# A change to a kernel

A Trainium2 kernel in raw Bass. Each change is traced through the code before it is run; then its result is given, and at the end why.

## The inputs

From the reference program:

~~~python
D_MODEL = 1024
BATCH = 1
SEQ = 256
DEPTH = 2
N_MIXERS = 2
HEAD_DIM = 64
N_HEADS = D_MODEL // HEAD_DIM
N_RWKV = (DEPTH + 1) // 2
N_MOBA = DEPTH // 2
DECAY_LORA = max(32, int(round(1.8 * D_MODEL ** 0.5 / 32)) * 32)
AAA_LORA = max(32, int(round(1.8 * D_MODEL ** 0.5 / 32)) * 32)
GATE_LORA = max(32, int(round(0.6 * D_MODEL ** 0.8 / 32)) * 32)
GN_EPS = HEAD_DIM * 1e-5
MOBA_BLOCK = 256
MOBA_TOPK = 3
Q_CHUNK = 128
ROPE_THETA = 10000.0
D_FF = -(-8 * D_MODEL // (3 * 256)) * 256
ALPHA = (2 * DEPTH) ** 0.25
BETA = (8 * DEPTH) ** -0.25
LN_EPS = 1e-5
DEPTH_2 = 1
N_MEM = 256
CONV_CH = D_MODEL
CONV_WIDTH = 31
N_HEADS_2 = 8
HEAD_DIM_2 = D_MODEL // N_HEADS_2
ATTN_W = N_HEADS_2 * HEAD_DIM_2
IDX_HEADS = 8
IDX_DIM = 64
TOPK_MAX = 256
Q_BLOCK = 128
X_HEADS = 4
X_HEAD_DIM = 128
X_W = X_HEADS * X_HEAD_DIM
D_FF_2 = 4 * D_MODEL
EPS = 1e-6
IN_SIZES = (CONV_CH, CONV_CH, ATTN_W, ATTN_W, ATTN_W, IDX_HEADS * IDX_DIM, IDX_DIM, IDX_HEADS, D_MODEL, D_MODEL)
def setup_inputs(seed=0):
    out = dict(first_inputs(seed))
    for name, value in second_inputs(seed + 1).items():
        if name != "x":
            out[name + "_2"] = value
    return out
def setup_inputs(seed=0):
    import zlib
    import numpy as np
    out = dict(_drawn_inputs(seed))
    spreads = {}
    factors = {'rwkv_w1': 5.401,
     'rwkv_w2': 5.311,
     'rwkv_a0': 4.056,
     'rwkv_k_k': 5.147,
     'rwkv_k_a': 3.688,
     'rwkv_gn_g': 3.933,
     'rwkv_gn_b': 6.626,
     'norm_mix_g_2': 3.373,
     'b_gate_2': 8.0,
     'conv_b_2': 3.853,
     'conv_ln_g_2': 7.099,
     'conv_ln_b_2': 7.965,
     'norm_x_g_2': 8.0,
     'norm_mem_g_2': 8.0,
     'norm_ffn_g_2': 9.617,
     'norm_final_g_2': 8.093}
    for name, (base, spread) in spreads.items():
        noise = np.random.default_rng([zlib.crc32(name.encode()), seed]).standard_normal(out[name].shape)
        drawn = base * np.exp(spread * noise) if base else spread * noise
        out[name] = __import__('jax').numpy.asarray(drawn.astype(out[name].dtype))
    for name, factor in factors.items():
        out[name] = (out[name] * factor).astype(out[name].dtype)
    return out
~~~

## The kernel

This version passes the check below. Parts that the changes do not touch are left out, as marked.

~~~python
from contextlib import ExitStack
import numpy as np
import concourse.bass as bass
from concourse import mybir
F32 = mybir.dt.float32
F32R = mybir.dt.float32r
ALU = mybir.AluOpType
ACT = mybir.ActivationFunctionType
AX = mybir.AxisListType.X
C = 1024
T = 256
KT = 8
# ... lines 13 to 49 left out
    same = (p // 64) == (f // 64)
# ... lines 51 to 66 left out
        self.engine, self.sem, self.n = engine, sem, 0
# ... lines 68 to 115 left out
def build(nc, a, out):
    ctx = ExitStack()
    with ctx:
# ... lines 119 to 121 left out
        Hb = ctx.enter_context(nc.sbuf_tensor("Hb", [128, 2048], F32))
        with nc.sbuf_tensor("SL", [128, 2048], F32R) as SL, nc.sbuf_tensor("XH", [128, 2048], F32R) as XH:
# ... lines 124 to 127 left out
        VX = ctx.enter_context(nc.sbuf_tensor("VX", [128, 2, 512], F32))
        ST = ctx.enter_context(nc.sbuf_tensor("ST", [128, 512], F32))
        HV = ctx.enter_context(nc.sbuf_tensor("HV", [128, 32], F32))
        with nc.sbuf_tensor("PA", [128, NPA], F32) as PA:
# ... lines 132 to 137 left out
        with nc.sbuf_tensor("PF", [128, 2048], F32) as PF, nc.sbuf_tensor("HH", [128, 2, 512], F32R) as HH, \
                nc.sbuf_tensor("HL", [128, 2, 512], F32R) as HL:
            pass
        with nc.sbuf_tensor("PK", [128, 6384], F32), nc.sbuf_tensor("KL", [128, 2048], F32R) as KL:
            pass
        PH = ctx.enter_context(nc.sbuf_tensor("PH", [128, NPA - NLOW], F32))
        PS = [ctx.enter_context(nc.psum_tensor(f"PS{i}", [128, 512], F32)) for i in range(8)]
        def sem(n):
            return ctx.enter_context(nc.semaphore(n))
# ... lines 147 to 155 left out
        s_kq, s_nm, s_nr, s_rs_, s_gr, s_gk = (sem(n) for n in ("k_sq", "k_norm_mm", "k_norm", "r_out", "r_decayed", "k_decayed"))
        s_ks, s_yp, s_bm, s_bv = (sem(n) for n in ("k_scaled", "rk_out", "bonus_mm", "bonus_out"))
# ... lines 158 to 160 left out
        s_rh, s_rr, s_sv, s_sa, s_st, s_ss = (sem(n) for n in ("rhs_mm", "rhs", "solve_mm", "solved", "state_mm", "state"))
        s_ou, s_yy, s_zero = sem("y_mm"), sem("y_out"), sem("zeroed")
# ... lines 163 to 211 left out
        VV = take(2048).rearrange("p (t c) -> p t c", t=2)
        YY = take(2048).rearrange("p (t c) -> p t c", t=2)
        SG = take(512).rearrange("p (m t) -> p m t", m=2)
        AR = take(4096).rearrange("p (m c s t) -> p m c s t", m=8, c=2, s=2)
        BE = take(2048).rearrange("p (m t) -> p m t", m=8)
        KA = take(2048).rearrange("p (m t) -> p m t", m=8)
        DX = take(8)
        take = area(PA, 0)
        BV = PA[:, NLOW - 2048:NLOW].rearrange("p (t c) -> p t c", t=2)
        XX = take(2048).rearrange("p (k t) -> p k t", k=8)
        XM = [take(2048).rearrange("p (k t) -> p k t", k=8) for _ in range(2)]
        P2 = take(2048)
        TW = take(256)
        TA = take(256)
        cs = take(516).rearrange("p (a t) -> p a t", t=129)
        sg, aa0, aa1, qq, kS1 = (take(512) for _ in range(5))
        kS0, rS0, kk0 = (PA[:, 12288 + 512 * n:12800 + 512 * n] for n in range(3))
        take = area(PA, NLOW + 2048)
        EE2 = [take(516).rearrange("p (a t) -> p a t", t=129) for _ in range(2)]
        EI0 = take(512)
        take = area(PA, NLOW + 12808)
        EI1, rS1 = take(512), take(512)
        EI2, kS2, rS2, kk2 = (EI0, EI1), (kS0, kS1), (rS0, rS1), (kk0, PA[:, 0:512])
        RN, POW = ST[:, 192:200], ST[:, 184:192]
        NS = [[Xb[:, 0:432], Xb[:, 432:864], Xb[:, 864:1232], Xb[:, 1232:1664], Hb[:, 0:496]],
              [PA[:, 8192 + o:8192 + o + n] for o, n in ((0, 432), (432, 432), (864, 368), (1232, 432), (1664, 496))]]
        TD = [Hb[:, 512:1024], PA[:, 10368:10880]]
        DB = [v3(Hb[:, 1024:1280], 16), v3(PA[:, 10880:11136], 16)]
        PR = [Hb[:, 1280:1536], PA[:, 11136:11392]]
        XC = [v3(Hb[:, 1792:2048], 16), v3(PA[:, 11392:11648], 16)]
        ROWS = [(14, 13, 12, 11, 10, 9), (8, 7, 6), (5, 4), (3, 2), (1, 0)]
        MEM = PA[:, NPA - 2048:NPA].rearrange("p (t c) -> p t c", t=2)
        MT = PA[:, NPA - 4096:NPA - 2048].rearrange("p (k t) -> p k t", k=8)
        MSQ = PA[:, NPA - 4096:NPA - 2048].rearrange("p (t c) -> p t c", t=2)
        MEM_OUT = [KX[:, u, :] for u in range(4)] + [VX[:, u % 2, 256 * (u // 2):256 * (u // 2) + 256] for u in range(4)]
        MEM_AT = [PS[5][:, 0:256], PS[4][:, 0:256]] * 4
        w2v, a2v = P2[0:64, 0:1024], P2[64:128, 0:1024]
        mid, nmid, em = ST[:, 32:36], ST[:, 36:40], ST[:, 40:44]
        take = area(PA, 0)
        AT = take(8192).rearrange("p (i s t) -> p i s t", i=16, s=4)
        BT = KX[:, 0:2, :].rearrange("p a t -> p (a t)").rearrange("p (m n) -> p m n", m=4)
        KTt = KX[:, 2:4, :].rearrange("p a t -> p (a t)").rearrange("p (m n) -> p m n", m=4)
        RR = VX[:, 0, :].rearrange("p (g n) -> p g n", g=2)
        SS = VX[:, 1, :].rearrange("p (m e n) -> p m e n", m=4, e=2)
        SA = PA[:, NLOW + 12808:NLOW + 13832].rearrange("p (g n) -> p g n", g=4)
        GT_ = PA[:, 12288:14336].rearrange("p (t c) -> p t c", t=2)
        SQ = AR[:, 0, :, :, :].rearrange("p c s t -> p (c s t)")
        Xi = Hb[:, :].rearrange("p (g n) -> p g n", g=4)
        XZ = Sb[:, :].rearrange("p (g a n) -> p g a n", g=4, a=2)
        Xq, Zq = XZ[:, :, 0, :], XZ[:, :, 1, :]
        Wq = Xb[:, 0:1024].rearrange("p (g n) -> p g n", g=4)
        i4 = ident.unsqueeze(1).broadcast_to([128, 4, 128])
        m16 = cst('m16').unsqueeze(1).broadcast_to([128, 4, 128])
        blk = cst('blk').rearrange("p (b r) -> p b r", b=4).unsqueeze(1).broadcast_to([128, 2, 4, 16])
        eye16 = cst('eye16').unsqueeze(1).broadcast_to([128, 16, 16])
        def row_at(r):
            b = [r in rows for rows in ROWS].index(True)
            o = sum(16 * (16 - q) for q in ROWS[b] if q > r)
            return b, o, o + 16 * (16 - r)
        def lvl(l):
            off = CST['lvl'][0] + 64 * (l - 4)
            return CB[:, off:off + 64].unsqueeze(1).broadcast_to([128, 4, 64])
# ... lines 274 to 285 stand in the diff
        take = area(PH, 0)
        QQ = take(2048).rearrange("p (k t) -> p k t", k=8)
        KK = take(2048).rearrange("p (k t) -> p k t", k=8)
        V2 = take(2048).rearrange("p (t c) -> p t c", t=2)
        OT = take(2048).rearrange("p (k t) -> p k t", k=8)
        raw = [take(512) for _ in range(2)]
        rc = [take(512) for _ in range(2)]
        TMP = take(3072)
        OTf = OT.rearrange("p k t -> p (k t)")
        cosb = cst('cos').unsqueeze(1).broadcast_to([128, 2, 256])
        sinb = cst('sin').unsqueeze(1).broadcast_to([128, 2, 256])
        take = area(PH, 0)
        UB = take(8 * 286).rearrange("p (k t) -> p k t", k=8)
        CV = take(2048).rearrange("p (k t) -> p k t", k=8)
        Q3 = take(2048).rearrange("p (k t) -> p k t", k=8)
        K3 = take(2048).rearrange("p (k t) -> p k t", k=8)
        V3 = take(2048).rearrange("p (t c) -> p t c", t=2)
        GC = take(2048).rearrange("p (k t) -> p k t", k=8)
        GA = take(2048).rearrange("p (k t) -> p k t", k=8)
        TM3 = take(3072)
        WI = take(16)
        SC = take(384)
        sgb = [TM3[:, i * 512:(i + 1) * 512] for i in range(2)]
        QI = TM3[:, 1024:2048].rearrange("p (k t) -> p k t", k=4)
        KI = TM3[:, 2048:2304]
        RL = [TM3[:, 2304:2688], TM3[:, 2688:3072]]
        CVf = CV.rearrange("p k t -> p (k t)")
        cmean, crst, SQC = K3[:, 0, :], K3[:, 1, :], Q3.rearrange("p k t -> p (k t)")
        AO, MX = (XH, SL), (XH, KL)
        sp = [(0, 128), (128, 384)]
        def hp(h):
            return slice(64 * (h % 2), 64 * (h % 2) + 64)
        class Att:
# ... lines 319 to 334 left out
        A3 = Att(24, 4, lambda h: Q3[:, h, :], lambda h: KX[:, h, :], lambda h, s: VX[:, s, h * 128:h * 128 + 128],
                 lambda h: (slice(0, 128), Q3[:, h, :], True), 1, 128 ** -0.5, False, TM3, (0, 1, 2, 3, 4, 5), None)
        OUTS = {0: 0, 16: 8, 24: 16}
        def wcols(M, c0, n, k0=0, kn=8):
            src = M[k0 * 128:(k0 + kn) * 128, c0:c0 + n].rearrange("(k p) n -> p k n", p=128)
            return (lambda r: r[:, 0:kn * n].rearrange("p (k n) -> p k n", k=kn)), src
        def sync_program(d):
# ... lines 342 to 346 left out
            def gains(name, g_, b_):
                piece(name, (lambda r: r[:, 0:1024], g_.broadcast_to([128, 1024])),
                      (lambda r: r[:, 1024:2048], b_.broadcast_to([128, 1024])))
            def ffn(f, n, units, w_in, w_down):
                for j in range(n + 1):
                    if j < n:
                        for u, un in enumerate(units):
                            piece(f'f{f}{un}{j}', wcols(w_in, u * 256 * n + 256 * j, 256))
                        if j == 1 and f < 2:
                            if f == 0:
                                d.wait_ge(s_yy, 8)
                            else:
                                d.wait_ge(s_pv, 16)
                            for g_, h in ((a['lnmg'], 0), (a['lnmb'], 1)):
                                d.dma_start(GB[:, 1024 * h:1024 * h + 1024], g_[f:f + 1, :].broadcast_to([128, 1024])).then_inc(s_gb, 16)
# ... lines 362 to 442 left out
            piece('nfin', (lambda r: r[:, 0:1024], a['nfin'].broadcast_to([128, 1024])))
# ... lines 444 to 453 left out
        def act_k(k, two=None):
            h, l = two or (AH, AL)
            return h[:, k * 256:k * 256 + 256], l[:, k * 256:k * 256 + 256]
        def act_kt(k, tt, two=None):
# ... lines 458 to 460 left out
        def wsl(name, n, k, c0, c1):
            s = W[name] % NW
            return v3(WH[s], n)[:, k, c0:c1], v3(WL[s], n)[:, k, c0:c1]
        def tensor_program(e):
# ... lines 465 to 527 left out
            def memory_turn(kps):
                e.wait_ge(s_nv, 1)
                e.wait_ge(s_na, 1)
                e.wait_ge(s_yy, 4)
                for kp in kps:
                    if kp >= 2:
                        e.wait_ge(s_mte, kp - 1)
                    for m in range(2):
                        for tt in range(2):
                            k = 2 * kp + m
                            o_ = PS[2 + kp % 2][:, (2 * m + tt) * 128:(2 * m + tt + 1) * 128]
                            t = e.transpose(o_, MEM[:, tt, k * 128:(k + 1) * 128], ident)
# ... lines 540 to 546 left out
            def to_chan(name, src, banks, between=None):
                for tt in range(2):
# ... lines 549 to 558 left out
                    for k in range(8):
                        o_ = PS[banks[k // 2]][:, (2 * (k % 2) + tt) * 128:(2 * (k % 2) + tt + 1) * 128]
                        t = e.transpose(o_, src[:, tt, k * 128:(k + 1) * 128], ident)
# ... lines 562 to 583 left out
            def down(f, n, j, tt, mem_units):
# ... lines 585 to 589 left out
                for h in range(2):
                    for m in range(2):
                        c0 = m * 256 + tt * 128
                        hh = HH[:, j % 2, c0:c0 + 128], HL[:, j % 2, c0:c0 + 128]
# ... lines 594 to 678 left out
            for m, (c0, c1) in enumerate([(0, 128), (128, 160)]):
                for k in range(8):
                    if m == 0:
                        mixed(2, k)
                    t = e.matmul(PS[7 - 4 * m][0:c1 - c0, 0:256], wv[:, k, c0:c1], XM[0][:, k, :], start=k == 0, stop=k == 7)
# ... lines 684 to 697 left out
            def decay(j):
# ... lines 699 to 704 left out
                for m in range(2):
                    c0 = (2 * j + m) * 128
                    e.matmul(PS[4][:, m * 256:m * 256 + 256], w2v[:, c0:c0 + 128], TW[0:64, :], start=True, stop=True)
                    t = e.matmul(PS[5][:, m * 256:m * 256 + 256], a2v[:, c0:c0 + 128], TA[64:128, :], start=True, stop=True)
                t.then_inc(s_dz, 1)
            def bonus(j):
                e.wait_ge(s_yp, j + 1)
                if j:
                    e.wait_ge(s_bv, j)
# ... lines 714 to 718 left out
            def form(half, g, banks):
                for n in range(4):
                    c, h, m, pp = prob(half, g, n)
                    b = banks[n % len(banks)]
                    at = 16 * half + 4 * g + n
                    rhs = AR[pp, m, c, :, :].rearrange("p s t -> p (s t)")
                    if n >= len(banks) or (half == 0 and g):
                        e.wait_ge(s_at, at - len(banks) + 1)
                    e.matmul(PS[b][:, 0:256], BE[pp, m, c * 128:c * 128 + 128], rhs, start=True, stop=True)
                    e.matmul(PS[b][:, 256:512], KA[pp, m, c * 128:c * 128 + 128], rhs, start=True, stop=True).then_inc(s_fm, 1)
# ... lines 729 to 740 left out
            def block_form(half, pair):
# ... lines 742 to 744 left out
                for n in range(4):
                    for t in range(2):
                        c, h, m, pp = prob(half, pair + 2 * t, n)
                        o_ = 256 * t + 128 * (n // 2)
                        x = e.matmul(PS[2 + n % 2][:, o_:o_ + 128], BE[pp, m, c * 128:c * 128 + 128], AR[pp, m, c, 0, :],
# ... lines 750 to 764 left out
            def block_turn(half, g, b):
                e.wait_ge(s_zb, 4 * half + g + 1)
                for n in range(4):
                    ns = slice(n * 64, n * 64 + 64)
                    for q in (slice(0, 64), slice(64, 128)):
                        t = e.matmul(PS[b][q, ns], Zq[q, g, ns], ident[q, q], start=True, stop=True)
                t.then_inc(s_zt, 1)
            decay(0)
            for j in range(4):
                for n, (name, i, slot) in enumerate(((f'k{j}', 4, 0), (f'r{j}', 5, 1))):
                    e.wait_ge(*landed(name))
                    if j:
                        e.wait_ge(*((s_kq, j), (s_rs_, j))[n])
# ... lines 778 to 807 left out
            def invert_w(half, l, g):
# ... lines 809 to 817 left out
                    e.wait_ge(s_xz, at - 3)
                if g >= 2:
                    e.wait_ge(s_wt, at - 1)
                for n in range(4):
                    ns = slice(n * 64, n * 64 + 64)
                    o_ = PS[g % 2][:, ns]
                    if l < 6:
                        for q in (slice(0, 64), slice(64, 128)):
                            t = e.matmul(o_[q, :], AT[q, 4 * g + n, 0, q], Zq[q, g, ns], start=True, stop=True)
                    else:
                        t = e.matmul(o_[64:128, :], AT[0:64, 4 * g + n, 0, 64:128], Zq[0:64, g, ns], start=True, stop=True)
                t.then_inc(s_iw, 1)
            def invert_xz(half, l, g):
                bank = PS[4 + g]
                at = 12 * half + 4 * (l - 4) + g
                e.wait_ge(s_wt, at + 1)
                if l == 4:
                    e.wait_ge(s_xb, 8 if half else g + 1)
                    if half == 0 and g == 2:
                        e.wait_ge(s_bv, 4)
                for n in range(4):
                    ns = slice(n * 64, n * 64 + 64)
                    if l < 6:
                        for q in (slice(0, 64), slice(64, 128)):
                            t = e.matmul(bank[q, ns], Wq[q, g, ns], Xq[q, g, ns], start=True, stop=True)
                    else:
                        t = e.matmul(bank[0:64, ns], Wq[64:128, g, ns], Xi[64:128, g, n * 128 + 64:n * 128 + 128], start=True, stop=True)
                if l < 6:
                    for n in range(4):
                        ns, zs = slice(n * 64, n * 64 + 64), slice(256 + n * 64, 320 + n * 64)
                        for q in (slice(0, 64), slice(64, 128))[0:6 - l]:
                            t = e.matmul(bank[q, zs], Xq[q, g, ns], Wq[q, g, ns], start=True, stop=True)
                t.then_inc(s_ix, 1)
# ... lines 851 to 868 stand in the diff
                for m in range(4):
                    for e_ in range(2):
                        h = 8 * half + 2 * m + e_
                        g, n = (h % 8) // 4, h % 4
                        pp = slice(64 * e_, 64 * e_ + 64)
                        e.matmul(PS[6][pp, m * 64:m * 64 + 64], KTt[:, m, pp], VV[:, 0, h * 64:h * 64 + 64], start=True, stop=False)
                        t = e.matmul(PS[6][pp, m * 64:m * 64 + 64], BT[:, m, pp], SA[:, g, n * 64:n * 64 + 64], start=False, stop=True)
                t.then_inc(s_st, 1)
            def outputs(half, c, parts=(0, 1)):
                for gg in parts:
                    g, b = 2 * c + gg, 2 + gg
                    if c == 1:
                        e.wait_ge(s_sa, 4 * half + g + 1)
                        e.wait_ge(s_rr, 4 * half + g + 1)
# ... lines 883 to 895 stand in the diff
                    b = (4, 5, 0, 1)[2 * tt + h]
                    e.matmul(PS[b][:, :], SG[:, 0, tt * 128:tt * 128 + 128], ring('g2')[:, h * 512:h * 512 + 512], start=True, stop=False)
                    e.matmul(PS[b][:, :], SG[0:32, 1, tt * 128:tt * 128 + 128], ring('g2')[0:32, 1024 + h * 512:1536 + h * 512],
                             start=False, stop=True).then_inc(s_gt, 1)
            e.wait_ge(*landed('g2'))
            e.wait_ge(s_dt, 4)
            gates(0)
            norm_spread(3)
            e.wait_ge(s_kq, 4)
            e.wait_ge(s_rs_, 4)
            gates(1)
            e.wait_ge(s_sn, 5)
            e.wait_ge(s_gta, 2)
            for g in range(4):
                block_turn(0, g, 2 + g)
            e.wait_ge(s_gta, 4)
            e.wait_ge(s_gk, 2)
            e.wait_ge(s_xb, 2)
            for g in range(4):
                form(0, g, [0, 1, 2, 3])
            bonus(3)
            e.wait_ge(s_gk, 4)
            e.wait_ge(s_xb, 4)
            turned(0, [4, 5])
            def turn_y(part):
                for tt in range(2):
                    e.wait_ge(s_yn, 2 * part + tt + 1)
                    for k in range(4 * part, 4 * part + 4):
                        o_ = PS[k // 2][:, (2 * (k % 2) + tt) * 128:(2 * (k % 2) + tt + 1) * 128]
                        t = e.transpose(o_, YY[:, tt, k * 128:(k + 1) * 128], ident)
                        if tt and k % 2:
                            t.then_inc(s_tr, 1)
            for half in range(2):
# ... lines 929 to 958 left out
                if half == 0:
                    e.wait_ge(s_sa, 2)
                    form(1, 0, [0, 1, 5])
                e.wait_ge(s_ss, half + 1)
                e.wait_ge(s_yy, 4 * half + 2)
# ... lines 964 to 982 left out
                e.wait_ge(s_yy, 3)
# ... lines 984 to 992 left out
            e.wait_ge(s_yy, 8)
# ... lines 994 to 1206 left out
            def cross_values(i):
# ... lines 1208 to 1211 left out
                e.matmul(PS[b][:, 0:256], VX[:, 0, i * 128:i * 128 + 128], pt[:, 0:256], start=True, stop=False)
                e.matmul(PS[b][:, 0:256], VX[:, 1, i * 128:i * 128 + 128], pt[:, 256:512], start=False, stop=True).then_inc(s_pv, 1)
# ... lines 1214 to 1242 left out
        def scalar_program(s):
            own_act = Own(s, s_ao)
            hi_n = 0
            def ahead(name, n=2):
                nonlocal hi_n
                while hi_n < len(SPLIT) and RING.index(SPLIT[hi_n]) <= RING.index(name) + n:
# ... lines 1249 to 1251 left out
                    s.activation(WH[hi_n % NW], ring(SPLIT[hi_n]), ACT.Copy, bias=0.0, scale=1.0).then_inc(s_hi, 1)
# ... lines 1253 to 1255 left out
            def y_out(part):
                s.wait_ge(s_tr, 2 * part + 1)
                for m in range(2):
                    t = s.activation(XT[:, 4 * part + m, :], PS[2 * part][:, m * 256:(m + 1) * 256], ACT.Copy, bias=0.0, scale=1.0)
                t.then_inc(s_tca, 1)
                for c in (2 * part, 2 * part + 1):
                    s.wait_ge(s_tcv if c % 2 else s_tca, part + 1)
                    sl = slice(c * 512, c * 512 + 512)
                    s.activation(AH[:, sl], Xb[:, sl], ACT.Copy, bias=0.0, scale=1.0).then_inc(s_th, 1)
            def chan_out(name, dst, banks):
                n = CHAN.index(name)
                g_, b_ = GAINS[name]
                for kp in range(5):
                    if kp in (0, 2):
                        s.wait_ge(s_tr, 4 * n + kp + 1)
                        for m in range(2):
                            k = 2 * kp + m
                            pv = PS[banks[kp]][:, m * 256:(m + 1) * 256]
                            if g_ is None:
                                t = s.activation(dst[:, k, :], pv, ACT.Copy, bias=0.0, scale=1.0)
# ... lines 1276 to 1278 left out
                    if kp:
# ... lines 1280 to 1282 left out
                        s.activation(AH[:, sl], Xb[:, sl], ACT.Copy, bias=0.0, scale=1.0).then_inc(s_th, 1)
            def rounded(src, chunks, scale=1.0, into=AH):
                for c in chunks:
                    sl = slice(c * 512, c * 512 + 512)
                    s.activation(into[:, sl], src[:, sl], ACT.Copy, bias=0.0, scale=scale).then_inc(s_th, 1)
            def sqrt_table():
                s.activation(ST[:, 4:5], cst('ones')[:, 0:1], ACT.Sqrt, bias=0.0, scale=1.0)
            def square(tt, h):
                sl = slice(h * 512, h * 512 + 512)
                o_ = ST[:, 2 * tt + h:2 * tt + h + 1]
                s.activation(S1[:, tt, sl], H[:, tt, sl], ACT.Square, bias=0.0, scale=1.0, accum_out=o_).then_inc(s_sq, 1)
# ... lines 1294 to 1296 left out
            def mem_out(u):
                s.wait_ge(s_mkv, u + 1)
                s.activation(MEM_OUT[u], MEM_AT[u], ACT.Copy, bias=0.0, scale=1.0).then_inc(s_mkvo, 1)
# ... lines 1300 to 1312 left out
            def small(dst, name, banks):
                piece_done(name)
                for m, b in enumerate(banks):
                    t = s.activation(dst[:, 256 * m:256 * m + 256], PS[b][:, 256:512], ACT.Copy, bias=0.0, scale=1.0)
                t.then_inc(s_fc, 1)
            def ffn(f, gated):
                n, at = FFN_N[f], FFN_AT[f]
                for j in range(n + 1):
                    if j < n:
# ... lines 1322 to 1342 left out
                        s.activation(HH[:, j % 2, :], HTf[:, j % 2, :], ACT.Copy, bias=0.0, scale=1.0).then_inc(s_fhh, 1)
                    if j >= 1:
                        ahead(f'f{f}d{j - 1}', 1 if j == n else 2)
            def turned_heads(A, i):
                at = A.at
                if 2 <= i < A.nh + 2:
                    h = i - 2
                    s.wait_ge(s_pt, at + h + 1)
                    s.activation(A.PT[:, h % 2, 0:A.W], PS[A.banks[2 + h % 2]][:, 0:A.W], ACT.Copy, bias=0.0, scale=1.0).then_inc(s_pta, 1)
                if i >= 3:
                    h = i - 3
                    _, dst, last = A.outp(h)
                    if last:
                        s.wait_ge(s_pv, at + h + 1)
                        s.activation(dst, PS[A.banks[4 + (h // A.od) % 2]][:, 0:256], ACT.Copy, bias=0.0, scale=1.0).then_inc(s_oa, 1)
# ... lines 1358 to 1375 left out
            s.activation(TA[64:128, :], PS[6][64:128, 0:256], ACT.Copy, bias=0.0, scale=1.0).then_inc(s_low, 1)
# ... lines 1377 to 1381 left out
            for h in range(2):
                for tt in range(2):
                    s.wait_ge(s_vp, 4 * h + tt + 3)
                    s.activation(VV[:, tt, h * 512:h * 512 + 512], PS[(0, 1, 2, 4)[2 * h + tt]][:, :], ACT.Copy, bias=0.0, scale=1.0).then_inc(s_vv, 1)
# ... lines 1386 to 1398 left out
            def exps(j):
                s.wait_ge(s_mid, j + 1)
                if j >= 2:
                    s.wait_ge(s_yp, j - 1)
                    s.wait_ge(s_gk, j - 1)
# ... lines 1404 to 1408 left out
            def rows_out(half, b):
                n = sum(16 * (16 - r) for r in ROWS[b])
                s.wait_ge(s_se, 5 * half + b + 1)
                s.activation(NS[half][b], PS[2 + b % 2][:, 0:n], ACT.Copy, bias=0.0, scale=1.0).then_inc(s_sn, 1)
            def block_turned(half, g, b):
                s.wait_ge(s_zt, 4 * half + g + 1)
                s.activation(Xq[:, g, :], PS[b][:, 0:256], ACT.Copy, bias=0.0, scale=1.0).then_inc(s_xb, 1)
            decay(0)
            exps(0)
            for j in range(4):
                kS, kk, rS = kS2[j % 2], kk2[j % 2], rS2[j % 2]
                s.wait_ge(s_kr, 2 * j + 1)
                s.activation(kS, PS[0][:, :], ACT.Copy, bias=0.0, scale=1.0)
                for m in range(2):
                    sl = slice(m * 256, m * 256 + 256)
                    t = s.activation(kk[:, sl], PS[0][:, sl], ACT.Copy, bias=0.0, scale=vec('k_k', 2 * j + m))
                own_act(t)
                own_act.done()
                if j:
                    s.wait_ge(s_nb, j)
                s.activation(qq, kk, ACT.Square, bias=0.0, scale=1.0).then_inc(s_kq, 1)
                if j < 3:
                    decay(j + 1)
                    exps(j + 1)
                else:
                    for b in range(4):
                        rows_out(0, b)
                s.wait_ge(s_nr, j + 1)
                s.activation(v3(qq, 64), RN.unsqueeze(2).broadcast_to([128, 8, 64]), ACT.Copy, bias=0.0, scale=1.0).then_inc(s_nq, 1)
                s.wait_ge(s_kr, 2 * j + 2)
                if j >= 2:
                    s.wait_ge(s_bm, j - 1)
                s.activation(rS, PS[1][:, :], ACT.Copy, bias=0.0, scale=1.0).then_inc(s_rs_, 1)
            rows_out(0, 4)
            def turned(half):
                for n, dst in enumerate((BT, KTt)):
                    s.wait_ge(s_tu, 2 * half + n + 1)
                    s.activation(dst.rearrange("p m n -> p (m n)"), PS[n if half else 4 + n][:, :], ACT.Copy, bias=0.0, scale=1.0).then_inc(s_tua, 1)
            def inverted(half, l, g):
                s.wait_ge(s_ix, 12 * half + 4 * (l - 4) + g + 1)
                bank = PS[4 + g]
                if l == 6:
                    t = s.activation(v3(Xi[0:64, g, :], 128)[:, :, 64:128], v3(bank[0:64, 0:256], 64), ACT.Copy, bias=0.0, scale=1.0)
                elif l == 5:
                    s.activation(Zq[0:64, g, :], bank[0:64, 256:512], ACT.Copy, bias=0.0, scale=1.0)
                    for q in (slice(0, 64), slice(64, 128)):
                        t = s.activation(v3(Xi[q, g, :], 128)[:, :, q], v3(bank[q, 0:256], 64), ACT.Copy, bias=0.0, scale=1.0)
                else:
                    t = s.activation(XZ[:, g, :, :].rearrange("p a n -> p (a n)"), bank[:, :], ACT.Copy, bias=0.0, scale=1.0)
# ... lines 1458 to 1478 stand in the diff
            def gn_sqrt(n, c, half):
                va_ = ST[:, 136 + 16 * (2 * c + half):144 + 16 * (2 * c + half)]
                s.wait_ge(s_g3, n)
                s.activation(va_, va_, ACT.Sqrt, bias=0.0, scale=1.0).then_inc(s_g4, 1)
            s.wait_ge(s_bm, 3)
            s.wait_ge(s_gk, 3)
            for tt in range(2):
                for h in range(2):
                    s.wait_ge(s_gt, 2 * tt + h + 1)
                    s.activation(GT_[:, tt, h * 512:h * 512 + 512], PS[(4, 5, 0, 1)[2 * tt + h]][:, :], ACT.Copy, bias=0.0, scale=1.0).then_inc(s_gta, 1)
            for g in range(4):
                block_turned(0, g, 2 + g)
            turned(0)
            lower = Xi[64:128, :, :].rearrange("p g (n c) -> p (g n) c", n=4)[:, :, 0:64]
            s.activation(lower, cst('ones')[64:128, 0:64].unsqueeze(1).broadcast_to([64, 16, 64]), ACT.Copy, bias=0.0, scale=0.0)
            s.wait_ge(s_mem, 16)
            for tt in range(2):
                for h in range(2):
                    sl = slice(h * 512, h * 512 + 512)
                    s.activation(MSQ[:, tt, sl], MEM[:, tt, sl], ACT.Square, bias=0.0, scale=1.0,
                                 accum_out=ST[:, 2 * tt + h:2 * tt + h + 1]).then_inc(s_sq, 1)
            def memory_turned(kps):
                for kp in kps:
                    s.wait_ge(s_mt, kp + 1)
                    for m in range(2):
                        t = s.activation(MT[:, 2 * kp + m, :], PS[2 + kp % 2][:, m * 256:(m + 1) * 256], ACT.Copy,
                                         bias=0.0, scale=vec('nmem', 2 * kp + m))
                    t.then_inc(s_mte, 1)
            for half in range(2):
                for l in range(4, 7):
                    if (half, l) == (0, 5):
                        s.wait_ge(s_rv, 1)
# ... lines 1511 to 1524 left out
                    if (half, l) == (0, 6):
# ... lines 1526 to 1528 left out
                        s.activation(MEM[:, 1, :], MEM[:, 1, :], ACT.Copy, bias=0.0, scale=ST[:, 61:62]).then_inc(s_na, 1)
# ... lines 1530 to 1572 left out
            def rope_raw(u, name):
# ... lines 1574 to 1576 left out
                s.activation(raw[u % 2], PS[4 + u % 4][:, :], ACT.Copy, bias=0.0, scale=1.0).then_inc(s_rw, 1)
            def moba_v(h, banks, name, half_mm):
                for tt in range(2):
                    s.wait_ge(s_ho, half_mm) if tt == 0 else piece_done(name)
                    s.activation(V2[:, tt, h * 512:h * 512 + 512], PS[banks[tt]][:, :], ACT.Copy, bias=0.0, scale=1.0).then_inc(s_v2, 1)
# ... lines 1582 to 1653 left out
            def chan_to(dst, j, name, b):
                piece_done(name)
                s.activation(dst[:, 2 * j:2 * j + 2, :].rearrange("p m t -> p (m t)"), PS[b][:, :], ACT.Copy, bias=0.0, scale=1.0).then_inc(s_q2, 1)
            def dsa_v(h, banks, name, half_mm):
                for tt in range(2):
                    s.wait_ge(s_ho, half_mm) if tt == 0 else piece_done(name)
                    s.activation(V3[:, tt, h * 512:h * 512 + 512], PS[banks[tt]][:, :], ACT.Copy, bias=0.0, scale=1.0).then_inc(s_q2, 1)
# ... lines 1661 to 1667 left out
            s.activation(KI, PS[2][:, 0:256], ACT.Copy, bias=0.0, scale=1.0)
            s.activation(WI.rearrange("p (t n) -> p t n", t=2), v3(PS[2][:, 256:512], 128)[:, :, 120:128], ACT.Copy,
# ... lines 1670 to 1742 left out
            def cross_q(j):
                piece_done(f'xq{j}')
                for m in range(2):
                    t = s.activation(Q3[:, 2 * j + m, :], PS[(6, 4)[m] if j == 0 else 7][:, 256 * m:256 * m + 256], ACT.Copy, bias=0.0, scale=1.0)
# ... lines 1747 to 1755 left out
            def cross_turned(i):
# ... lines 1757 to 1759 left out
                s.activation(A3.PT[:, i % 2, :], PS[2 + i % 2][:, :], ACT.Copy, bias=0.0, scale=1.0).then_inc(s_pta, 1)
            def cross_out(i):
                s.wait_ge(s_pv, 25 + i)
                s.activation(Q3[:, i, :], PS[4 + i % 2][:, 0:256], ACT.Copy, bias=0.0, scale=1.0).then_inc(s_oa, 1)
# ... lines 1764 to 1798 left out
        def vector_program(v):
# ... lines 1800 to 2018 left out
            def decay(j):
# ... lines 2020 to 2025 left out
                else:
                    v.wait_ge(s_zero, 1)
# ... lines 2028 to 2034 left out
            def bonus(j):
# ... lines 2036 to 2039 left out
                per_head = PS[7][:, 0:8].rearrange("p (t h) -> p t h", t=2).unsqueeze(3).broadcast_to([128, 2, 4, 64])
                v.tensor_tensor(heads_(BV), per_head, heads_(VV), ALU.mult).then_inc(s_bv, 1)
            def formed(half, g, banks):
                for n in range(4):
                    v.wait_ge(s_fm, 16 * half + 4 * g + n + 1)
                    v.tensor_tensor(AT[:, 4 * g + n, :, :].rearrange("p s t -> p (s t)"), PS[banks[n % len(banks)]][:, :], cst('atm'), ALU.mult).then_inc(s_at, 1)
                if half:
                    unit(half, g)
            def unit(half, g):
                a_ = AT[:, 4 * g:4 * g + 4, 0, :]
                v.wait_ge(s_at, 16 * half + 4 * g + 4)
                v.tensor_tensor(a_, a_, i4, ALU.add).then_inc(s_ad, 1)
            def carried(j):
                EE = EE2[j % 2]
                v.wait_ge(s_ee, j + 1)
                for m in range(2):
                    v.tensor_tensor(DX[:, 2 * j + m:2 * j + m + 1], EE[:, 2 * m, 128:129], em[:, 2 * m + 1:2 * m + 2], ALU.mult)
            def keys(j):
# ... lines 2058 to 2062 left out
                ARa = AR[:, 2 * j:2 * j + 2, :, 0, :].rearrange("p m c t -> p (m c) t")
# ... lines 2064 to 2080 left out
            def gate_bonus(c):
                gn = ring('gn')
                if c == 0:
                    v.wait_ge(*landed('gn'))
                    v.wait_ge(s_gta, 4)
                    v.wait_ge(s_bv, 4)
# ... lines 2087 to 2113 left out
            def block_wide(half, g):
                own_dve.done()
                for e_ in range(2):
                    o = 8 * (g % 2) + 4 * e_ + 2 * (g // 2)
                    z = Zq[:, g, :].rearrange("p (u e b r) -> p u e b r", u=2, e=2, b=4)[:, :, e_, :, :]
                    xc = XC[half][:, o:o + 2, :].unsqueeze(2).broadcast_to([128, 2, 4, 16])
                    t = v.tensor_tensor(z, xc, blk, ALU.mult)
                t.then_inc(s_zb, 1)
            decay(0)
            for j in range(4):
                carried(j)
                if j >= 2:
                    block(0, 2 * j - 4)
                    block(0, 2 * j - 3)
                if j:
                    keys(j - 1)
                if j >= 2:
                    bonus(j - 2)
                if j < 3:
                    decay(j + 1)
                v.wait_ge(s_nm, j + 1)
                own_dve.done()
                v.tensor_scalar(RN, PS[6][:, 0:8], 1e-24, None, ALU.max).then_inc(s_nx, 1)
            block_inverse(0)
            for g in range(4):
                block_wide(0, g)
            bonus(2)
            keys(3)
            for g in range(4):
                formed(0, g, [0, 1, 2, 3])
                unit(0, g)
            bonus(3)
            def inverse_w(half, l, g):
                v.wait_ge(s_iw, 12 * half + 4 * (l - 4) + g + 1)
                bank = PS[g % 2][:, 0:256]
                if l < 6:
                    t = v.tensor_tensor(v3(Wq[:, g, :], 64), v3(bank, 64), lvl(l), ALU.mult)
                else:
                    t = v.tensor_copy(Wq[64:128, g, :], bank[64:128, :])
                t.then_inc(s_wt, 1)
            def state(half):
                v.wait_ge(s_st, half + 1)
                v.wait_ge(s_zero, 2)
                for m in range(4):
                    for e_ in range(2):
                        pp = slice(64 * e_, 64 * e_ + 64)
                        t = v.tensor_scalar(SS[pp, m, e_, :], PS[6][pp, m * 64:m * 64 + 64], DX[pp, 4 * half + m:4 * half + m + 1], None, ALU.mult)
                t.then_inc(s_ss, 1)
            def group_norm(n, c, half, step):
                Y = YY[:, c, half * 512:half * 512 + 512]
                Y3 = v3(Y, 64)
                o_ = 128 + 16 * (2 * c + half)
                mu_, va_ = ST[:, o_:o_ + 8], ST[:, o_ + 8:o_ + 16]
                if step == 0:
                    v.wait_ge(s_yy, 4 * half + 2 * c + 2)
                    own_dve(v.tensor_reduce(mu_, Y3, AX, ALU.add))
                if step == 1:
                    own_dve.done()
                    own_dve(v.tensor_scalar(mu_, mu_, 1.0 / 64, None, ALU.mult))
                    own_dve.done()
                    v.tensor_tensor(Y3, Y3, mu_.unsqueeze(2).broadcast_to([128, 8, 64]), ALU.subtract).then_inc(s_g1, 1)
                if step == 3:
                    v.wait_ge(s_g2, n)
                    own_dve(v.tensor_reduce(va_, v3(SQ, 64), AX, ALU.add))
                    own_dve.done()
                    v.tensor_scalar(va_, va_, 1.0 / 64, GN_EPS, ALU.mult, ALU.add).then_inc(s_g3, 1)
                if step == 5:
                    v.wait_ge(s_g4, n)
                    own_dve(v.reciprocal(va_, va_))
                    own_dve.done()
                    own_dve(v.tensor_tensor(Y3, Y3, va_.unsqueeze(2).broadcast_to([128, 8, 64]), ALU.mult))
                if step == 6:
                    v.wait_ge(s_gtg, c + 1)
                    own_dve.done()
                    own_dve(v.tensor_tensor(Y, Y, GT_[:, c, half * 512:half * 512 + 512], ALU.mult))
                if step == 7:
                    own_dve.done()
                    v.tensor_tensor(Y, Y, BV[:, c, half * 512:half * 512 + 512], ALU.add).then_inc(s_yn, 1)
            for half in range(2):
                for l in range(4, 7):
                    for g in range(4):
                        inverse_w(half, l, g)
# ... lines 2196 to 2397 left out
            for c in range(2):
                cv = CV[:, 4 * c:4 * c + 4, :]
                v.tensor_tensor(cv, cv, cmean.unsqueeze(1).broadcast_to([128, 4, 256]), ALU.subtract).then_inc(s_cc, 1)
# ... lines 2401 to 2407 left out
            for c in range(2):
                cv = CV[:, 4 * c:4 * c + 4, :]
                v.tensor_tensor(cv, cv, crst.unsqueeze(1).broadcast_to([128, 4, 256]), ALU.mult).then_inc(s_cn, 1)
# ... lines 2411 to 2465 left out
            remainder('xo', Q3.rearrange("p k t -> p (k t)"), range(2))
            ahead('xo0')
            v.wait_ge(s_ho, 11)
            add_h(0, 0, XO)
            v.wait_ge(s_ho, 12)
            add_h(0, 1, XO)
            rms_scaled(3, 0)
            piece_done('xo0')
            add_h(1, 0, XO)
            piece_done('xo1')
            add_h(1, 1, XO)
            rms_scaled(3, 1)
            chan_out('nffn', XT, [0, 1, 2, 3])
            ffn(2, False)
            for n in range(4):
                if n == 3:
                    piece_done('f2d15')
                else:
                    v.wait_ge(s_dn, 7 + n)
                add_h(n // 2, n % 2)
                if n % 2:
                    final(n // 2)
        def gpsimd_program(g):
            own_pool = Own(g, s_go)
            own_pool(g.memset(POW, -0.5))
            g.memset(cs[:, :, 0:1], 0.0).then_inc(s_zero, 1)
            for j in range(4):
                ARr = AR[:, 2 * j:2 * j + 2, :, 1, :].rearrange("p m c t -> p (m c) t")
                g.wait_ge(s_nx, j + 1)
                own_pool.done()
                g.tensor_tensor(RN, RN, POW, ALU.pow).then_inc(s_nr, 1)
                g.wait_ge(s_rs_, j + 1)
                g.tensor_tensor(ARr, v3(rS2[j % 2], 128), EE2[j % 2][:, :, 1:129], ALU.mult).then_inc(s_gr, 1)
                g.wait_ge(s_ks, j + 1)
                g.tensor_tensor(KA[:, 2 * j:2 * j + 2, :].rearrange("p m t -> p (m t)"), kS2[j % 2], EI2[j % 2], ALU.mult).then_inc(s_gk, 1)
            g.wait_ge(s_gk, 4)
            g.wait_ge(s_bv, 4)
            g.wait_ge(s_rs_, 4)
            g.memset(SS, 0.0).then_inc(s_zero, 1)
            def h_out(q):
                gains = ring('ln1') if q == 1 else GB
                if q == 1:
                    g.wait_ge(*landed('ln1'))
                else:
                    g.wait_ge(s_gb, 16 * (q + 2))
                g.wait_ge(s_ly, 2 * q + 2)
                g.wait_ge(s_lx, q + 1)
                for tt in range(2):
                    g.wait_ge(s_lo, W['mv1s'] + 1 + tt if q == 1 else W[f'f{q // 2}d1'] + 1 + 4 * tt)
                    own_pool(g.tensor_tensor(H[:, tt, :], S1[:, tt, :], gains[:, 0:1024], ALU.mult))
                    if q != 1:
                        g.wait_ge(s_lo, W[f'f{q // 2}d1'] + 3 + 4 * tt)
                    own_pool.done()
                    t = g.tensor_tensor(H[:, tt, :], H[:, tt, :], gains[:, 1024:2048], ALU.add)
                t.then_inc(s_lh, 1)
            h_out(0)
            h_out(1)
            for u in range(8):
                g.wait_ge(s_rw, u + 1)
                if u >= 2:
                    g.wait_ge(s_rp, u - 1)
                g.tensor_tensor(rc[u % 2].rearrange("p (m t) -> p m t", m=2), raw[u % 2].rearrange("p (m t) -> p m t", m=2),
                                cosb, ALU.mult).then_inc(s_rc, 1)
            h_out(2)
            gains = ring('ln3')
            g.wait_ge(*landed('ln3'))
            g.wait_ge(s_ly, 7)
            for h in range(2):
                sl = slice(h * 512, h * 512 + 512)
                own_pool(g.tensor_tensor(H[:, 0, sl], S1[:, 0, sl], gains[:, sl], ALU.mult))
                own_pool.done()
                g.tensor_tensor(H[:, 0, sl], H[:, 0, sl], gains[:, 1024 + h * 512:1536 + h * 512], ALU.add).then_inc(s_h3g, 1)
            g.memset(UB[:, :, 0:30], 0.0).then_inc(s_pad, 1)
        block = ctx.enter_context(nc.Block())
# ... lines 2540 to 2597 left out
~~~

## The check

Each version is built for the chip and then run in the instruction-level simulator with its race detector on. The run must end, and the outputs must be finite and agree with the reference within bounds. A version can fail by a data race, a semaphore race, a deadlock, NaN or inf, wrong values, a read of memory that it has not written, or a refusal by the build. The simulator fills memory that was never written with NaN and refuses most reads of bytes that still belong to an earlier tile. The race detector takes semaphore waits and drains, with what follows from them, as order. Queue order serves between TensorE's matmuls and transposes, except in the row-tile case below; on another engine it does not order a compute instruction's write after an earlier compute instruction's read, whatever the distance. It also counts as data races, when nothing orders them, two engines on one PSUM bank and 32-partition quadrant, reads included; two matmuls from different row tiles of one tiling mode into one bank and quadrant; and two Pool instructions in which different Q7 cores both read or both write the same 16 partitions, the cores being counted from each operand's start partition. A wait on an engine's compute instruction covers its earlier compute instructions. Most reads of SBUF or PSUM bytes last written under another tensor's name are refused, padding included.

## Change 1, to the kernel above

~~~diff
--- before.py
+++ after.py
@@ -274,12 +274,6 @@
         def prob(half, g, n):
             h = 8 * half + 4 * (g % 2) + n
             return g // 2, h, h // 2, slice(64 * (h % 2), 64 * (h % 2) + 64)
-        def own(ap):
-            q = ap.rearrange("p (q e x) -> p q e x", q=2, e=2)
-            return [q[:, :, e_, 64 * e_:64 * e_ + 64] for e_ in range(2)]
-        def by_head(ap):
-            q = ap.rearrange("p (q e x) -> p q e x", q=2, e=2)
-            return [q[:, :, e_, :] for e_ in range(2)]
         GTf = v3(PF[:, 0:1024], 512)
         HTf = v3(PF[:, 1024:2048], 512)
         GB = PH[:, 4096:6144]
@@ -851,18 +845,16 @@
             def rhs_of(half, g):
                 for n in range(4):
                     c, h, m, pp = prob(half, g, n)
-                    ns = slice(n * 128, n * 128 + 128)
-                    t = e.matmul(PS[g][:, ns], AT[:, 4 * g + n, 2, :], VV[:, c, m * 128:m * 128 + 128], start=True, stop=c == 0)
+                    ns = slice(n * 64, n * 64 + 64)
+                    t = e.matmul(PS[g][:, ns], AT[:, 4 * g + n, 2, :], VV[:, c, h * 64:h * 64 + 64], start=True, stop=c == 0)
                     if c == 1:
-                        t = e.matmul(PS[g][:, ns], AR[:, m, 1, 0, :], SS[:, m - 4 * half, :, :].rearrange("p e n -> p (e n)"),
-                                     start=False, stop=True)
+                        t = e.matmul(PS[g][:, ns], AR[:, m, 1, 0, :], SS[:, m - 4 * half, h % 2, :], start=False, stop=True)
                 t.then_inc(s_rh, 1)
             def solve(half, g):
                 e.wait_ge(s_rr, 4 * half + g + 1)
                 for n in range(4):
-                    q = 128 * (n // 2)
-                    t = e.matmul(PS[4 + g][:, n * 128:n * 128 + 128], Xi[:, g, n * 128:n * 128 + 128], RR[:, g % 2, q:q + 128],
-                                 start=True, stop=True)
+                    ns = slice(n * 64, n * 64 + 64)
+                    t = e.matmul(PS[4 + g][:, ns], Xi[:, g, n * 128:n * 128 + 128], RR[:, g % 2, ns], start=True, stop=True)
                 t.then_inc(s_sv, 1)
             def state(half):
                 e.wait_ge(s_sa, 4 * half + 2)
@@ -883,13 +875,11 @@
                     for n in range(4):
                         _, h, m, pp = prob(half, g, n)
                         i = 4 * g + n
-                        ns = slice(n * 128, n * 128 + 128)
-                        q = 128 * (n // 2)
-                        e.matmul(PS[b][:, ns], AT[:, i, 3, :], VV[:, c, m * 128:m * 128 + 128], start=True, stop=False)
-                        t = e.matmul(PS[b][:, ns], AT[:, i, 1, :], SA[:, g, q:q + 128], start=False, stop=c == 0)
+                        ns = slice(n * 64, n * 64 + 64)
+                        e.matmul(PS[b][:, ns], AT[:, i, 3, :], VV[:, c, h * 64:h * 64 + 64], start=True, stop=False)
+                        t = e.matmul(PS[b][:, ns], AT[:, i, 1, :], SA[:, g, ns], start=False, stop=c == 0)
                         if c == 1:
-                            t = e.matmul(PS[b][:, ns], AR[:, m, 1, 1, :], SS[:, m - 4 * half, :, :].rearrange("p e n -> p (e n)"),
-                                         start=False, stop=True)
+                            t = e.matmul(PS[b][:, ns], AR[:, m, 1, 1, :], SS[:, m - 4 * half, h % 2, :], start=False, stop=True)
                     t.then_inc(s_ou, 1)
             def gates(tt):
                 for h in range(2):
@@ -1458,21 +1448,15 @@
                 t.then_inc(s_xz, 1)
             def rhs_out(half, g):
                 s.wait_ge(s_rh, 4 * half + g + 1)
-                for o_, i_ in zip(by_head(RR[:, g % 2, :]), own(PS[g][:, :])):
-                    t = s.activation(o_, i_, ACT.Copy, bias=0.0, scale=1.0)
-                t.then_inc(s_rr, 1)
+                s.activation(RR[:, g % 2, :], PS[g][:, 0:256], ACT.Copy, bias=0.0, scale=1.0).then_inc(s_rr, 1)
             def solved(half, g):
                 s.wait_ge(s_sv, 4 * half + g + 1)
-                for o_, i_ in zip(by_head(SA[:, g, :]), own(PS[4 + g][:, :])):
-                    t = s.activation(o_, i_, ACT.Copy, bias=0.0, scale=1.0)
-                t.then_inc(s_sa, 1)
+                s.activation(SA[:, g, :], PS[4 + g][:, 0:256], ACT.Copy, bias=0.0, scale=1.0).then_inc(s_sa, 1)
             def outputs(half, c):
                 for gg in range(2):
                     s.wait_ge(s_ou, 4 * half + 2 * c + gg + 1)
                     c0 = half * 512 + gg * 256
-                    for o_, i_ in zip(by_head(YY[:, c, c0:c0 + 256]), own(PS[2 + gg][:, :])):
-                        t = s.activation(o_, i_, ACT.Copy, bias=0.0, scale=1.0)
-                    t.then_inc(s_yy, 1)
+                    s.activation(YY[:, c, c0:c0 + 256], PS[2 + gg][:, 0:256], ACT.Copy, bias=0.0, scale=1.0).then_inc(s_yy, 1)
             def gn_square(n, c, half):
                 s.wait_ge(s_g1, n)
                 s.activation(SQ, YY[:, c, half * 512:half * 512 + 512], ACT.Square, bias=0.0, scale=1.0).then_inc(s_g2, 1)
~~~

### Trace

1. The hunks, in order.
 - Hunk 1 deletes the helpers `own` and `by_head`.
 - `rhs_of`: output slices of PS[g] go from 128 to 64 columns. The operand VV goes from a head pair to one head, and SS from both `e` planes to plane `h % 2`.
 - `solve`: PS[4+g] slices become 64 wide, and the RR operand becomes `ns`.
 - `outputs` (tensor): PS[b], b = 2 + gg, slices become 64 wide, and VV, SA and SS are taken per head.
 - Scalar `rhs_out`, `solved` and `outputs`: two strided copies become one copy of columns 0:256. The increments of s_rr, s_sa and s_yy stay.

2. Does the new VV slice name the same head as the kept half of the old one? `prob` gives h = 8*half + 4*(g % 2) + n and m = h//2.
 - First trip, half 0, g 0, n 0: h = 0, m = 0. Old columns are 0:128, of which `own` kept x = 0:64; new columns are 0:64.
 - Middle trip, half 0, g 3, n 1: c = 1, h = 5, m = 2. Old columns are 256:384, keeping x = 64:128, which is 320:384; new is 5*64 = 320:384.
 - Last trip, half 1, g 3, n 3: h = 15, m = 7. Old kept 960:1024; new is 960:1024, the end of VV's 1024 columns.
 Because 8*half and 4*(g % 2) are even, h % 2 equals n % 2, the same `e` that `own` used. Same data, in bounds.

3. Does the layout in PSUM match what the scalar copy now reads? Formerly `own` read columns n*128 + 64*e to +64, and `by_head` placed them at q*128 + e*64 = n*64 for n = 2q + e. Now the matmuls write n*64 directly: 0:64, 64:128, 128:192, 192:256. The copy of 0:256 lands each head at n*64 of the destination. RR[:, g % 2, :] is 512/2 = 256 wide, SA[:, g, :] is 1024/4 = 256, and YY's slice c0:c0+256 is 256. All shapes are [128, 256] on both sides.

4. Is the state term for c = 1 still right when only one plane of SS is read? SS has shape (m 4, e 2, n 64). `state` on Vector writes `SS[pp, m, e_, :]` with pp = 64*e_ to +64, so plane e holds head e's state on its own 64 partitions. The other 64 partitions of that plane come from `g.memset(SS, 0.0).then_inc(s_zero, 1)`, and Vector waits `v.wait_ge(s_zero, 2)` before writing. The stationary AR[:, m, 1, 0, :] carries both heads' channels over 128 partitions, so contraction over plane `h % 2` multiplies the other head's channels by zero. For half 1, g 2, n 3: h = 11, m = 5, index m - 4 = 1, plane 1. That is exactly the kept half of the old product. The other-head partitions are written zeros, so no NaN enters.

5. Solve: for g 0, n 2, the old RR slice was q = 128, columns 128:256, with x = 0:64 kept, so 128:192. New `ns` is 128:192. For n = 3 old kept 192:256, and new is 192:256. The stationary `Xi[:, g, n * 128:n * 128 + 128]` is untouched. The output is [128, 64] from K = 128, M = 128, N = 64, which agrees.

6. Outputs: the SA operand had q = 128*(n//2), the kept half being n*64; new `ns` matches. AT[:, i, 3, :], AT[:, i, 1, :] and AR[:, m, 1, 1, :] are unchanged as stationary operands. `state` on the tensor queue already reads `SA[:, g, n * 64:n * 64 + 64]`, so SA's layout was n*64 before and is still.

7. Could the accumulate flags clash now that four 64-column groups sit closer in one bank? The Trainium skill's PSUM page says a first matmul clears the bits of the whole 2 KiB bank over the written quadrants, leaving data in place, so two groups open at once in one bank and quadrant, both with start=True, would break. In `rhs_of` with c = 1, head n issues its start=True and then start=False before head n+1 begins. In `outputs` the two or three matmuls of one n are likewise consecutive. When n = 1 clears the bank's bits, n = 0 is finished and its data stays. With c = 0 the flags `stop=c == 0` close the group on the last issued matmul. Only one group is open at a time.

8. Are unwritten or foreign PSUM columns read? Columns 256:512 of PS[g], PS[4+g] and PS[2+gg] are no longer written here, and the three new copies read only 0:256. Every column of 0:256 is written by the four trips. The widest bank range used is 1 KiB, inside one bank.

9. Do the semaphores keep their counts and their cover? `rhs_out` formerly incremented s_rr once, on the second copy; now once, on the only copy. The same holds for s_sa and s_yy. So `e.wait_ge(s_rr, 4 * half + g + 1)` still follows all of RR's slot, and `e.wait_ge(s_sa, 4 * half + 2)` covers SA for g 0 and 1. For outputs, s_yy reaches 4 after half 0 and 8 after half 1, as `e.wait_ge(s_yy, 4)` and `e.wait_ge(s_yy, 8)` expect. No wait is removed on any engine. The tensor increments s_rh, s_sv and s_ou stay on the last matmul, and matmuls complete in program order per the Trainium skill's TensorE page.

10. Does any bank hazard appear? Banks and quadrants touched are unchanged, all four quadrants in each case, and the footprint only shrinks. Reuse such as RR slot g % 2 by g = 2 and 3, or PS[2+gg] after `rhs_of`, depends on call order in left-out lines, which the diff does not touch. Footprints are subsets of the old ones for PSUM and equal for RR, SA and YY, so any order that served before serves now. Row tiles: every altered matmul has K = 128 and M = 128, so no differing row tiles arise.

11. Operand legality: the moving operands are unit-step slices of 64 fp32 within a partition, and starts at multiples of 256 bytes from their bases keep element alignment. The Scalar copies read fp32 PSUM and write fp32 SBUF. A bare `own(` or `by_head(` appears in no printed line after the change; `own_act`, `own_dve` and `own_pool` are other objects. The left-out lines cannot be searched for them.

12. Weighing: the arithmetic drops only cross-head products that were computed and discarded. The riskiest new access is the single plane `SS[:, m - 4 * half, h % 2, :]`, closed by the memset of SS ordered through s_zero and by `SS[pp, m, e_, :]` placing each head in its plane. The remaining risk is a hidden user of a deleted helper. The forecast is that the version passes.

Verdict before the run: it passes the check (chance of passing: 96 in 100).

### Result

The version passed the check. It also gave the right result on a Trainium2 chip.

## Why change 1 passed

A near version failed with a data race:

~~~text
PsumBankConflict: PSUM bank conflict (core 0): PE WRITE(PS2) and the earlier PE WRITE(PS2) both use PSUM bank 2, partitions 0-31, and nothing orders them: the earlier instruction is PE instruction #664 and engine PE is only synchronized with PE instructions through #656. PSUM collision: two Tensor Engine matmuls from different row tiles (stationary operands at SBUF partitions 0 and 64, tiling mode 64x128) write the same PSUM bank quadrant (partitions 0-127 and 0-127) without ordering. The PE array runs different row tiles of one tiling mode concurrently; on trn2 this is NRT error 1004 (PSUM_COLLISION) at 4 or more fp32 columns per matmul and silently wrong sums at 1-2 columns.
[cut]
~~~

From that version to this one:

~~~diff
--- before.py
+++ after.py
@@ -253,5 +253,5 @@
         KTt = KX[:, 2:4, :].rearrange("p a t -> p (a t)").rearrange("p (m n) -> p m n", m=4)
         RR = VX[:, 0, :].rearrange("p (g n) -> p g n", g=2)
-        SS = VX[:, 1, 0:256].rearrange("p (m n) -> p m n", m=4)
+        SS = VX[:, 1, :].rearrange("p (m e n) -> p m e n", m=4, e=2)
         SA = PA[:, NLOW + 12808:NLOW + 13832].rearrange("p (g n) -> p g n", g=4)
         GT_ = PA[:, 12288:14336].rearrange("p (t c) -> p t c", t=2)
@@ -849,5 +849,5 @@
                     t = e.matmul(PS[g][:, ns], AT[:, 4 * g + n, 2, :], VV[:, c, h * 64:h * 64 + 64], start=True, stop=c == 0)
                     if c == 1:
-                        t = e.matmul(PS[g][:, ns], AR[pp, m, 1, 0, :], SS[pp, m - 4 * half, :], start=False, stop=True)
+                        t = e.matmul(PS[g][:, ns], AR[:, m, 1, 0, :], SS[:, m - 4 * half, h % 2, :], start=False, stop=True)
                 t.then_inc(s_rh, 1)
             def solve(half, g):
@@ -880,5 +880,5 @@
                         t = e.matmul(PS[b][:, ns], AT[:, i, 1, :], SA[:, g, ns], start=False, stop=c == 0)
                         if c == 1:
-                            t = e.matmul(PS[b][:, ns], AR[pp, m, 1, 1, :], SS[pp, m - 4 * half, :], start=False, stop=True)
+                            t = e.matmul(PS[b][:, ns], AR[:, m, 1, 1, :], SS[:, m - 4 * half, h % 2, :], start=False, stop=True)
                     t.then_inc(s_ou, 1)
             def gates(tt):
@@ -2138,6 +2138,9 @@
             def state(half):
                 v.wait_ge(s_st, half + 1)
-                t = v.tensor_tensor(SS, PS[6][:, 0:256].rearrange("p (m n) -> p m n", m=4),
-                                    DX[:, 4 * half:4 * half + 4].unsqueeze(2).broadcast_to([128, 4, 64]), ALU.mult)
+                v.wait_ge(s_zero, 2)
+                for m in range(4):
+                    for e_ in range(2):
+                        pp = slice(64 * e_, 64 * e_ + 64)
+                        t = v.tensor_scalar(SS[pp, m, e_, :], PS[6][pp, m * 64:m * 64 + 64], DX[pp, 4 * half + m:4 * half + m + 1], None, ALU.mult)
                 t.then_inc(s_ss, 1)
             def group_norm(n, c, half, step):
@@ -2480,4 +2483,8 @@
                 g.wait_ge(s_ks, j + 1)
                 g.tensor_tensor(KA[:, 2 * j:2 * j + 2, :].rearrange("p m t -> p (m t)"), kS2[j % 2], EI2[j % 2], ALU.mult).then_inc(s_gk, 1)
+            g.wait_ge(s_gk, 4)
+            g.wait_ge(s_bv, 4)
+            g.wait_ge(s_rs_, 4)
+            g.memset(SS, 0.0).then_inc(s_zero, 1)
             def h_out(q):
                 gains = ring('ln1') if q == 1 else GB
~~~

The easiest break is the carried-state term for `c == 1`. Once each head has its own 64 output columns, contracting only its own 64 partitions is tempting. The near version did this with `AR[pp, m, 1, 0, :]` and `SS[pp, m - 4 * half, :]`. There `pp` alternates between partitions 0:64 and 64:128 as `n` goes from 0 to 3, while every product lands in one bank over partitions 0-127. Its message reports stationary operands at partitions 0 and 64, mode 64x128, both writing PS2 with nothing ordering them. Likely these are neighbouring heads in `rhs_of` at g = 2 or in `outputs` at b = 2. The rule is in the message, and the PSUM page agrees: different row tiles of one tiling mode may not write one bank and quadrant without ordering.

This version keeps `AR[:, m, 1, 0, :]` with `SS[:, m - 4 * half, h % 2, :]`, so K is 128 and no two row tiles arise. The sum stays per head because `g.memset(SS, 0.0).then_inc(s_zero, 1)` zeroes both planes. `v.wait_ge(s_zero, 2)` then precedes the writes `SS[pp, m, e_, :]`, which fill only the owner's half. Each remaining start=True/start=False group ends before the next head begins in that bank, and the single copies read exactly the 256 columns written.

The trace in hindsight. The forecast was right. Step 4 decided the values: plane `h % 2` holds zeros on the other head's partitions. Step 10 decided the bank hazard with "every altered matmul has K = 128 and M = 128", which recounts correctly and is what the near version lacked, although step 12 ranked only the zeroed plane as the riskiest access. The head, column and semaphore counts in steps 2, 3, 5 and 9 recount correctly. Steps 10 and 11 rested partly on left-out lines: the call order that reuses RR and the banks, and a possible hidden user of `own` or `by_head`. The simulator pass settles both for that run, and the separate chip result shows right values there.

To carry over. When per-head matmuls are narrowed to share one PSUM bank, check that the contraction still starts at the same SBUF partition for every head. If full K is kept to ensure that, check that the other head's partitions hold zeros written and waited for beforehand.
